# A change to a kernel

A Trainium2 kernel in raw Bass for eight cores. Each change is traced through the code before it is run; then its result is given, and at the end why.

## The inputs

From the reference program:

~~~python
D_MODEL = 2048
BATCH = 4
SEQ = 2048
DEPTH = 1
D_MIX = D_MODEL
HEAD_DIM = 64
D_ATTN = D_MIX // 2
N_Q_HEADS = D_ATTN // HEAD_DIM
N_KV_HEADS = 2
Q_PER_KV = N_Q_HEADS // N_KV_HEADS
D_KV = N_KV_HEADS * HEAD_DIM
WINDOW = 128
BLOCK = WINDOW
D_SGU = D_MIX - D_ATTN
SGU_GROUPS = 8
SGU_GROUP_DIM = D_SGU // SGU_GROUPS
CHUNK = 128
D_IN = D_ATTN + 2 * D_KV + D_ATTN + 3 * D_SGU
EPS = 1e-6
def setup_inputs(seed: int = 0) -> dict:
    key = jax.random.key(seed)
    ks = jax.random.split(key, 14)
    f32 = jnp.float32
    x = jax.random.normal(ks[0], (BATCH, SEQ, D_MODEL), f32)
    c = jax.random.normal(ks[1], (BATCH, D_MODEL), f32)
    norm_g = 1.0 + 0.05 * jax.random.normal(ks[2], (DEPTH, D_MODEL), f32)
    w_ada = 0.5 * D_MODEL ** -0.5 * jax.random.normal(ks[3], (DEPTH, D_MODEL, 3 * D_MODEL), f32)
    b_ada = 0.02 * jax.random.normal(ks[4], (DEPTH, 3 * D_MODEL), f32)
    w_in = D_MODEL ** -0.5 * jax.random.normal(ks[5], (DEPTH, D_MODEL, D_IN), f32)
    attn_sinks = 0.5 * jax.random.normal(ks[6], (DEPTH, N_Q_HEADS), f32)
    sgu_ln_g = 1.0 + 0.05 * jax.random.normal(ks[7], (DEPTH, D_SGU), f32)
    sgu_ln_b = 0.02 * jax.random.normal(ks[8], (DEPTH, D_SGU), f32)
    sgu_w = CHUNK ** -0.5 * jax.random.normal(ks[9], (DEPTH, SGU_GROUPS, CHUNK, CHUNK), f32)
    sgu_b = 1.0 + 0.1 * jax.random.normal(ks[10], (DEPTH, SGU_GROUPS, CHUNK), f32)
    w_out = D_MIX ** -0.5 * jax.random.normal(ks[11], (DEPTH, D_MIX, D_MODEL), f32)
    final_g = 1.0 + 0.05 * jax.random.normal(ks[12], (D_MODEL,), f32)
    return {"x": x, "c": c, "norm_g": norm_g, "w_ada": w_ada, "b_ada": b_ada,
            "w_in": w_in, "attn_sinks": attn_sinks, "sgu_ln_g": sgu_ln_g,
            "sgu_ln_b": sgu_ln_b, "sgu_w": sgu_w, "sgu_b": sgu_b, "w_out": w_out,
            "final_g": final_g}
~~~

## The kernel

This version passes the check below. Parts that the changes do not touch are left out, as marked.

~~~python
import numpy as np
import concourse.bass as bass
import concourse.mybir as mybir
from concourse.bass_utils import run_bass_kernel_spmd
F32 = mybir.dt.float32
BF16 = mybir.dt.bfloat16
U32 = mybir.dt.uint32
ALU = mybir.AluOpType
AF = mybir.ActivationFunctionType
AX = mybir.AxisListType
D = 2048
T = 1024
TH = T + 128
NB = 8
D_IN = 5376
EPS = 1e-6
NCORES = 8
NEG = -1e30
Q0, U0, K0, V0, V1, GA0, VS0, GS0, OUT0 = 0, 8, 16, 17, 18, 19, 27, 35, 43
NU = 32
SC0, SH0, CO0, GT0 = 0, 4, 8, 12
SHIFT_AT = {9: 4, 11: 5, 13: 6, 15: 7}
GATE_AT = {22: 12, 24: 13, 29: 14, 32: 15}
OUTS = [(b, h) for h in range(2) for b in range(3)] + [(b, h) for b in range(3, 8) for h in range(2)]
FIN = [max(j for j, o in enumerate(OUTS) if o[0] == b) for b in range(8)]
MIX_AT = {42: 0, 43: 1, 44: 2, 47: 3, 49: 4, 51: 5, 53: 6, 55: 7}
def unit(i):
    half, r = i // 16, i % 16
    return r // 4, 4 * half + r % 4
STEP_POS = [(int(20.5 + 0.7 * k), int((20.5 + 0.7 * k) % 1 * 16)) for k in range(10)]
STEP_POS += [(VS0 + k, 15) for k in range(8)]
STEP_POS += [(int(35.8 + 0.78 * k), int((35.8 + 0.78 * k) % 1 * 16)) for k in range(10)]
STEP_POS += [(OUT0 + k, 15) for k in range(7)]
def steps(g, ends):
    return [k for k, (sg, kc) in enumerate(STEP_POS) if sg == g and (kc == 15) == ends]
def pr(g):
    return g if g < 3 else (g + 1) % 2
def build_nc():
    nc = bass.Bass("TRN2", target_bir_lowering=False)
    def din(name, shape):
        return nc.dram_tensor(name, list(shape), F32, kind="ExternalInput").ap()
    x_d = din("x", [TH, D])
    c_d = din("c", [D])
    ng_d = din("norm_g", [D])
    wada_d = din("w_ada", [D, 3 * D])
    bada_d = din("b_ada", [3 * D])
    win_d = din("w_in", [D, D_IN])
# ... lines 48 to 55 left out
    y_d = nc.dram_tensor("y", [T, D], F32, kind="ExternalOutput").ap()
    def shaped(ap, dims):
        if len(dims) == 1:
            return ap
        names = "abcd"[:len(dims)]
        sizes = dict(zip(names, dims))
        return ap.rearrange("p (%s) -> p %s" % (" ".join(names), " ".join(names)), **sizes)
    def own(name, dims, dtype, parts=128):
        n = int(np.prod(dims))
        return shaped(nc.alloc_sbuf_tensor("sb_" + name, [parts, n], dtype)[:, :], dims)
    def arena(name, nbytes):
        return nc.alloc_sbuf_tensor(name, [128, nbytes // 4], F32)
    def part(ar, off, dims, dtype):
        n = int(np.prod(dims)) * (2 if dtype == BF16 else 4)
        base = ar[:, off // 4:(off + n) // 4]
        if dtype == BF16:
            base = base.bitcast(BF16)
        return shaped(base, dims)
    aT_a = arena("aT", 32768)
    aT = part(aT_a, 0, [16, T], BF16)
    xs = [part(aT_a, 8192 * i, [D], F32) for i in range(3)]
    xn = [part(aT_a, 24576 + 4096 * i, [D], BF16) for i in range(2)]
# ... lines 78 to 85 left out
    Wtmp = part(qT_a, 4096, [8, 128], F32)
    vn_a = arena("vn", 16384)
    vn = part(vn_a, 0, [8, 1024], BF16)
    sq = part(vn_a, 0, [D], BF16)
    bl = part(vn_a, 4096, [1024], F32)
# ... lines 91 to 95 left out
    V = own("V", [9, 128], BF16)
    gate_bc = own("gate_bc", [D], F32)
    R = own("R", [8, 128], F32)
    WT = own("WT", [8, 128], BF16)
    P = own("P", [3, 4, 132], BF16)
# ... lines 101 to 105 left out
    tnh = part(tnh_a, 0, [1024], F32)
    mixb = [part(mrow_a, 0, [1024], F32), tnh]
    ident = own("ident", [128], BF16)
    identf = own("identf", [128], F32)
# ... lines 110 to 125 left out
    cst = own("cst", [88], F32)
    cT, badaT, ngT, lgT = cst[:, 0:16], cst[:, 16:64], cst[:, 64:80], cst[:, 80:88]
    tT = own("tT", [16], F32)
    cs = own("cs", [16], BF16)
# ... lines 130 to 133 left out
    rstd = own("rstd", [16], F32)
    fss = own("fss", [8, 4], F32)
    fsum = own("fsum", [8], F32)
    frt = own("frt", [8], F32)
    frs = own("frs", [8], F32)
    mhalf = own("mhalf", [1], F32)
    lnst = own("lnst", [8, 16], F32)
    sinkb = own("sinkb", [16], F32)
    hp = own("hp", [1], F32)
    nmax = own("nmax", [3, 4], F32)
    den = own("den", [3, 4], F32)
    rden = own("rden", [3, 4], F32)
    pp = [nc.alloc_psum_tensor("pp%d" % i, [128, 1024], F32) for i in range(4)]
    def pair(i):
        return pp[i][:, :]
    def pair_bf(i):
        return pp[i][:, :].bitcast(BF16).rearrange("p (c t) -> p c t", t=128)
    def bank(i, a=0, b=512, p=(0, 128)):
        return pp[i // 2][p[0]:p[1], (i % 2) * 512 + a:(i % 2) * 512 + b]
    SC = pp[2][:, :].rearrange("p (h k) -> p h k", h=4)
    PT = bank(6).bitcast(BF16)[:, 0:512].rearrange("p (h q) -> p h q", h=4)
    PV = bank(7, 0, 256)
    def sl(i, n=128):
        return slice(i * n, i * n + n)
    def sem(name):
        return nc.alloc_semaphore(name)
    d_c, d_cst, d_w, d_hp, d_gb, d_fg = sem("d_c"), sem("d_cst"), sem("d_w"), sem("d_hp"), sem("d_gb"), sem("d_fg")
    d_x = [sem("d_x%d" % i) for i in range(3)]
    d_ring = [sem("d_ring%d" % i) for i in range(6)]
    d_xd = [sem("d_xd%d" % i) for i in range(3)]
    d_od = [sem("d_od%d" % i) for i in range(3)]
    pe_su, pe_xt, pe_ada, pe_mt, pe_g = sem("pe_setup"), sem("pe_xt"), sem("pe_ada"), sem("pe_modt"), sem("pe_group")
    pe_S, pe_T, pe_PV, pe_mix, pe_sel, pe_o = sem("pe_scores"), sem("pe_ptrans"), sem("pe_pv"), sem("pe_mix"), sem("pe_gatesel"), sem("pe_out")
    act_gr = sem("act_gaterow")
    act_su, act_sq, act_ev, act_mr, act_t = sem("act_setup"), sem("act_sq"), sem("act_hT"), sem("act_modrow"), sem("act_tanh")
    act_q, act_u, act_hs, act_k, act_e, act_fs = sem("act_q"), sem("act_u"), sem("act_shift"), sem("act_k"), sem("act_exp"), sem("act_fsq")
    dve_su, dve_xn, dve_ev, dve_mod, dve_h = sem("dve_setup"), sem("dve_xn"), sem("dve_hT"), sem("dve_mod"), sem("dve_h")
    dve_q, dve_k, dve_v, dve_ga, dve_gs, dve_u = sem("dve_q"), sem("dve_k"), sem("dve_v"), sem("dve_ga"), sem("dve_gs"), sem("dve_u")
    dve_hs, dve_cb, dve_qc, dve_us = sem("dve_shift"), sem("dve_corrcol"), sem("dve_qcorr"), sem("dve_ugate")
    dve_bs, dve_ag, dve_ln, pool_gt, dve_mx = sem("dve_bnstats"), sem("dve_bnaggr"), sem("dve_ln"), sem("pool_gate"), sem("dve_mixadd")
    dve_cp, dve_max, dve_rd, act_n, dve_pt, dve_at = sem("dve_sel"), sem("dve_max"), sem("dve_rden"), sem("act_norm"), sem("dve_pt"), sem("dve_attn")
    dve_m, dve_a, dve_fr, dve_o = sem("dve_outmul"), sem("dve_resid"), sem("dve_fsum"), sem("dve_y")
    pool_su, pool_rt, pool_rs, pool_e, pool_ln = sem("pool_setup"), sem("pool_rtmp"), sem("pool_rstd"), sem("pool_eps"), sem("pool_lnrstd")
    pool_mix, pool_ml, pool_a, pool_ft, pool_fr = sem("pool_mix"), sem("pool_mixlast"), sem("pool_resid"), sem("pool_ftmp"), sem("pool_frstd")
    def wcol(dram, c0, n=512):
        return dram[:, c0:c0 + n].rearrange("(k p) n -> p k n", p=128)
    XD = ((act_sq, 9), (dve_xn, 9))
    tiles = [("q0", 0, ()), ("sc0", 1, ()), ("sc1", 2, ()), ("sc2", 3, ()),
# ... lines 182 to 187 left out
             ("w0", 1, ((pe_g, GS0),)), ("w1", 2, ((pe_g, GS0),)), ("w2", 0, ((pe_g, GS0 + 4),)),
             ("w3", 3, ((pe_g, OUT0),))]
    tile_at = {}
    uses = [0] * 6
# ... lines 192 to 206 left out
    src_of["kv"] = wcol(win_d, 1024, 256)
    def emptied(e, g):
        if g < U0:
            e.wait_ge(*((act_q, g // 2 + 1) if g % 2 == 0 else (dve_q, g // 2 + 1)))
        elif g < K0:
            e.wait_ge(*((act_u, (g - U0) // 2 + 1) if g % 2 == 0 else (dve_u, (g - U0) // 2 + 1)))
        elif g == K0:
            e.wait_ge(act_k, 2)
            e.wait_ge(dve_k, 2)
        elif g == V0:
            e.wait_ge(act_k, 4)
            e.wait_ge(dve_v, 2)
        elif g == V1:
            e.wait_ge(dve_v, 3)
        elif g < VS0:
            e.wait_ge(dve_ga, g - GA0 + 1)
        elif g < GS0:
            e.wait_ge(dve_ln, g - VS0 + 1)
        elif g < OUT0:
            e.wait_ge(dve_gs, g - GS0 + 1)
        else:
            e.wait_ge(dve_m, 2 * (g - OUT0) + 2)
    def shifted(e, c):
        if c % 3 == 2:
            e.wait_ge(act_hs, c // 3 + 1)
        else:
            e.wait_ge(dve_hs, c + 1 - (c + 1) // 3)
    with nc.Block() as block:
        @block.sync
        def _(e):
            for b in range(9):
                if b >= 3:
                    e.wait_ge(act_sq, b - 2)
                    e.wait_ge(dve_xn, b - 2)
                e.dma_start(out=xs[b % 3], in_=x_d[sl(b), :]).then_inc(d_x[b % 3], 16)
                if b == 2:
                    e.dma_start(out=br[1:2, :], in_=sb_d.unsqueeze(0)).then_inc(d_cst, 16)
# ... lines 244 to 248 left out
            e.dma_start(out=gate_bc, in_=bada_d[2 * D:3 * D].partition_broadcast(128)).then_inc(d_gb, 16)
            e.wait_ge(pe_g, OUT0)
            for b in range(NB):
                if b >= 3:
                    e.wait_ge(d_od[b % 3], 16 * (b // 3))
                if b == 2:
                    e.wait_ge(d_ring[3], tile_at["w3"][1])
                e.dma_start(out=xd[b % 3], in_=x_d[sl(b + 1), :]).then_inc(d_xd[b % 3], 16)
                if b == 2:
                    e.dma_start(out=fg_bc, in_=fg_d.partition_broadcast(128)).then_inc(d_fg, 16)
                if b >= 2:
                    e.wait_ge(dve_o, b - 1)
                    e.dma_start(out=y_d[sl(b - 2), :], in_=xd[(b - 2) % 3]).then_inc(d_od[(b - 2) % 3], 16)
            e.wait_ge(dve_o, 7)
            e.dma_start(out=y_d[sl(6), :], in_=xd[0]).then_inc(d_od[0], 16)
            for q in range(4):
                e.wait_ge(dve_o, 8 + q)
                e.dma_start(out=y_d[sl(7), sl(q, 512)], in_=xd[1][:, sl(q, 512)]).then_inc(d_od[1], 16)
            e.wait_ge(d_od[0], 16 * 3)
            e.wait_ge(d_od[1], 16 * 2 + 64)
            e.wait_ge(d_od[2], 16 * 2)
        @block.gpsimd
        def _(e):
            def load(name):
                slot, _, free = tile_at[name]
                for s, v in free:
                    e.wait_ge(s, v)
                out = ring[slot]
                if name == "kv":
                    out = out[:, :, 0:256]
                e.dma_start(out=out, in_=src_of[name]).then_inc(d_ring[slot], 16)
# ... lines 280 to 303 left out
            for b in range(9):
                e.wait_ge(act_sq, b + 1)
                e.tensor_scalar(out=rtmp[:, b:b + 1], in0=ssq[:, b:b + 1], scalar1=1.0 / D, scalar2=EPS,
                                op0=ALU.mult, op1=ALU.add).then_inc(pool_rt, 1)
                e.wait_ge(pool_rt, b + 1)
                e.tensor_tensor(out=rstd[:, b:b + 1], in0=rtmp[:, b:b + 1], in1=mhalf, op=ALU.pow).then_inc(pool_rs, 1)
# ... lines 310 to 313 left out
            def gate(t):
                e.wait_ge(act_gr, t - GT0 + 1)
                e.wait_ge(d_gb, 16)
                o = gate_bc[:, sl(t - GT0, 512)]
                e.tensor_tensor(out=o, in0=o, in1=modrow[:, t % 2], op=ALU.add).then_inc(pool_gt, 1)
            for name in ("sc3", "q1", "u0", "u1", "sh0", "sh1", "sh2", "sh3", "kv", "ga0", "ga1", "g0", "g1", "vs0", "vs1"):
                load(name)
            gate(GT0)
            load("g2")
            gate(GT0 + 1)
            load("gs0")
            for b in range(NB):
                e.wait_ge(dve_ag, b + 1)
                e.tensor_scalar(out=lnst[:, b, 14:15], in0=lnst[:, b, 13:14], scalar1=1.0, scalar2=EPS,
                                op0=ALU.mult, op1=ALU.add).then_inc(pool_e, 1)
                e.wait_ge(pool_e, b + 1)
                e.tensor_tensor(out=lnst[:, b, 15:16], in0=lnst[:, b, 14:15], in1=mhalf, op=ALU.pow).then_inc(pool_ln, 1)
                if b == 2:
                    load("g3")
                    gate(GT0 + 2)
                if b == 5:
                    load("gs1")
                    gate(GT0 + 3)
            for name in ("w0", "w1", "w2", "w3"):
                load(name)
            def mix(b):
                e.wait_ge(dve_mx, b + 1)
                m = mixb[b % 2].rearrange("p (a b) -> p a b", a=8)
                n = 7 if b == 0 else 8
                e.wait_ge(dve_us, n)
                e.tensor_tensor(out=aT[:, 8:8 + n, sl(b)], in0=m[:, 0:n], in1=aT[:, 8:8 + n, sl(b)],
                                op=ALU.mult).then_inc(pool_mix, 1)
                if b == 0:
                    e.wait_ge(dve_us, 8)
                    e.tensor_tensor(out=aT[:, 15, sl(b)], in0=m[:, 7], in1=aT[:, 15, sl(b)],
                                    op=ALU.mult).then_inc(pool_ml, 1)
            def norm(b):
                e.wait_ge(dve_fr, b + 1)
                e.tensor_scalar(out=frt[:, b:b + 1], in0=fsum[:, b:b + 1], scalar1=1.0 / D, scalar2=EPS,
                                op0=ALU.mult, op1=ALU.add).then_inc(pool_ft, 1)
                e.wait_ge(pool_ft, b + 1)
                e.tensor_tensor(out=frs[:, b:b + 1], in0=frt[:, b:b + 1], in1=mhalf, op=ALU.pow).then_inc(pool_fr, 1)
            mix(0)
            for j, (b, h) in enumerate(OUTS):
                if OUT0 + j in MIX_AT:
                    mix(MIX_AT[OUT0 + j])
                for f in range(NB):
                    if FIN[f] == j - 1:
                        norm(f)
                e.wait_ge(d_xd[b % 3], 16 * (b // 3 + 1))
                for i in range(2):
                    n, bt = 2 * j + i, 2 * h + i
                    if n < 31:
                        e.wait_ge(dve_m, n + 1)
                        e.tensor_tensor(out=xd[b % 3][:, sl(bt, 512)], in0=xd[b % 3][:, sl(bt, 512)], in1=tmp[n % 2],
                                        op=ALU.add).then_inc(pool_a, 1)
            norm(7)
        @block.scalar
        def _(e):
            def copy(out, in_, scale=1.0):
                return e.activation(out=out, in_=in_, func=AF.Copy, scale=scale)
# ... lines 375 to 382 left out
            def square(b):
                e.wait_ge(d_x[b % 3], 16 * (b // 3 + 1))
                if b >= 1:
                    e.wait_ge(act_sq, b)
                e.activation(out=sq, in_=xs[b % 3], func=AF.Square, accum_out=ssq[:, b:b + 1]).then_inc(act_sq, 1)
            square(0)
            for b in range(9):
                if b < 8:
                    square(b + 1)
                e.wait_ge(pe_xt, b + 1)
                copy(hT[:, 0:8, sl(b)], pair_bf(b % 2)[:, 0:8, :]).then_inc(act_ev, 1)
                if b == 6:
                    e.wait_ge(pool_su, 16)
                    copy(WT, Wtmp, 0.5).then_inc(act_su, 1)
            e.wait_ge(pe_su, 4)
            copy(R.rearrange("p a b -> p (a b)"), pair(2), 0.5).then_inc(act_su, 1)
            def mod_row(t, src):
                e.wait_ge(pe_ada, t + 1)
                if t >= 2:
                    e.wait_ge(*((pe_mt, t - 1) if t < GT0 + 2 else (pool_gt, t - GT0 - 1)))
                copy(modrow[:, t % 2], src).then_inc(act_mr, 1)
            def add_shift(c):
                e.wait_ge(dve_mod, 16)
                e.wait_ge(pe_g, K0)
                e.activation(out=hT[:, c], in_=hT[:, c], func=AF.Identity, bias=modT[:, c:c + 1]).then_inc(act_hs, 1)
            for t in range(4):
                mod_row(t, bank(6))
            for g in range(0, U0, 2):
                e.wait_ge(pe_g, g + 1)
                copy(qT[:, g], pair(pr(g)), 0.125).then_inc(act_q, 1)
            for g in range(U0, K0):
                if g % 2 == 0:
                    e.wait_ge(pe_g, g + 1)
                    copy(aT[:, g], pair(pr(g))).then_inc(act_u, 1)
                if g in SHIFT_AT:
                    mod_row(SHIFT_AT[g], bank(6))
# ... lines 419 to 426 left out
            for half in range(2):
                copy(kdup[64 * half:64 * half + 64, 0, 128:TH], pp[pr(K0)][0:64, :]).then_inc(act_k, 1)
            mod_row(CO0 + 2, bank(6))
            mod_row(CO0 + 3, bank(4))
            e.wait_ge(pe_g, V0 + 1)
            for half in range(2):
                copy(kdup[64 * half:64 * half + 64, 0, 0:128], bank(2 * pr(V0), 0, 128, p=(0, 64))).then_inc(act_k, 1)
            def exps(i):
                if 1 <= i <= NU:
# ... lines 436 to 448 left out
            tan = 0
            for g in range(GA0, OUT0):
                for k in steps(g, False):
                    if g not in GATE_AT or STEP_POS[k][1] <= 9:
                        exps(k)
                if g in GATE_AT:
                    t = GATE_AT[g]
                    mod_row(t, bank(2 * (1 - pr(g))))
                    e.wait_ge(pe_sel, t - GT0 + 1)
                    copy(modrow[:, t % 2], bank(2 * (1 - pr(g)) + 1), 0.5).then_inc(act_gr, 1)
                    for k in steps(g, False):
                        if STEP_POS[k][1] > 9:
                            exps(k)
                if g < VS0 or g >= GS0:
                    e.wait_ge(pe_g, g + 1)
                    e.wait_ge(dve_ga, min(tan, 8))
                    if tan >= 9:
                        e.wait_ge(dve_us, tan - 8)
                    e.activation(out=tnh, in_=pair(pr(g)), func=AF.Tanh, scale=0.5).then_inc(act_t, 1)
                    tan += 1
                for k in steps(g, True):
                    exps(k)
            for j, (b, h) in enumerate(OUTS):
# ... lines 472 to 484 left out
        def _(e):
            def tt(out, in0, in1, op):
                return e.tensor_tensor(out=out, in0=in0, in1=in1, op=op)
            def cp(out, in_):
                return e.tensor_copy(out=out, in_=in_)
            def ts(out, in0, s1, s2, op0, op1):
                return e.tensor_scalar(out=out, in0=in0, scalar1=s1, scalar2=s2, op0=op0, op1=op1)
            def stt(out, in0, s, in1, op0, op1):
                return e.scalar_tensor_tensor(out=out, in0=in0, scalar=s, in1=in1, op0=op0, op1=op1)
            e.memset(neg0, 0.0)
# ... lines 495 to 499 left out
            e.wait_ge(act_su, 1)
            stt(cs, tT, 1.0, cT, ALU.add, ALU.mult).then_inc(dve_su, 1)
            e.wait_ge(dve_su, 4)
            cp(cact, cs.unsqueeze(2).broadcast_to([128, 16, 32])).then_inc(dve_su, 1)
            def normal(b):
                e.wait_ge(pool_rs, b + 1)
                if b >= 2:
                    e.wait_ge(pe_xt, b - 1)
                ts(xn[b % 2], xs[b % 3], rstd[:, b:b + 1], None, ALU.mult, ALU.bypass).then_inc(dve_xn, 1)
            normal(0)
            for b in range(9):
                if b < 8:
                    normal(b + 1)
                e.wait_ge(pe_xt, b + 1)
                cp(hT[:, 8:16, sl(b)], pair_bf(b % 2)[:, 8:16, :]).then_inc(dve_ev, 1)
                if b == 2:
                    e.wait_ge(pe_su, 2)
                    cp(Wtmp.rearrange("p a b -> p (a b)"), pair(2)).then_inc(dve_su, 1)
                if b == 7:
                    e.wait_ge(pe_su, 3)
                    e.wait_ge(d_cst, 32)
                    cp(br[0:1, :], pp[2][0:1, :]).then_inc(dve_su, 1)
            e.wait_ge(d_hp, 32)
            ts(neg0[:, 0:128], hp[:, 0:1].broadcast_to([128, 128]), -1.0, -NEG, ALU.add, ALU.mult).then_inc(dve_su, 1)
            def columns(t, col):
                e.wait_ge(pe_mt, t + 1)
                return stt(modT[:, col:col + 4], bank(7, col, col + 4), 0.5, badaT[:, col:col + 4], ALU.mult,
                           ALU.add).then_inc(dve_mod, 1)
            def shift(j):
                columns(SH0 + j, 4 * j)
                e.wait_ge(dve_mod, 8 + 2 * j + 1)
                cp(shc[:, 4 * j:4 * j + 4], modT[:, 4 * j:4 * j + 4].unsqueeze(2).broadcast_to([128, 4, 32])).then_inc(dve_mod, 1)
            for j in range(4):
                columns(SC0 + j, 16 + 4 * j)
                e.wait_ge(dve_mod, 2 * j + 1)
                stt(geff[:, 4 * j:4 * j + 4], modT[:, 16 + 4 * j:20 + 4 * j], 1.0, ngT[:, 4 * j:4 * j + 4],
                    ALU.add, ALU.mult).then_inc(dve_mod, 1)
                e.wait_ge(dve_mod, 2 * j + 2)
                e.wait_ge(act_ev, 9)
                e.wait_ge(dve_ev, 9)
                for c in range(4 * j, 4 * j + 4):
                    ts(hT[:, c], hT[:, c], geff[:, c:c + 1], None, ALU.mult, ALU.bypass).then_inc(dve_h, 1)
            for g in range(1, U0, 2):
                e.wait_ge(pe_g, g + 1)
                ts(qT[:, g], pair(pr(g)), 0.125, None, ALU.mult, ALU.bypass).then_inc(dve_q, 1)
            for g in range(U0, K0):
                if g % 2 == 1:
                    e.wait_ge(pe_g, g + 1)
                    cp(aT[:, g], pair(pr(g))).then_inc(dve_u, 1)
                if g in SHIFT_AT:
                    shift(SHIFT_AT[g] - SH0)
            e.wait_ge(pe_g, K0)
            for c in range(16):
                if c % 3 != 2:
                    ts(hT[:, c], hT[:, c], modT[:, c:c + 1], None, ALU.add, ALU.bypass).then_inc(dve_hs, 1)
            e.wait_ge(pe_mt, CO0 + 2)
            ts(qb, bank(7, 32, 40), 0.125, None, ALU.mult, ALU.bypass).then_inc(dve_cb, 1)
            e.wait_ge(dve_cb, 1)
            e.wait_ge(act_q, 4)
            for c in range(8):
                ts(qT[:, c], qT[:, c], qb[:, c:c + 1], None, ALU.add, ALU.bypass).then_inc(dve_qc, 1)
            e.wait_ge(pe_g, K0 + 1)
            for half in range(2):
                cp(kdup[64 * half:64 * half + 64, 1, 128:TH], pp[pr(K0)][64:128, :]).then_inc(dve_k, 1)
            e.wait_ge(pe_g, V0 + 1)
            for half in range(2):
                cp(kdup[64 * half:64 * half + 64, 1, 0:128], bank(2 * pr(V0), 0, 128, p=(64, 128))).then_inc(dve_k, 1)
            ts(V[:, 0:4].rearrange("p a b -> p (a b)"), bank(2 * pr(V0) + 1), 0.5, None, ALU.mult,
               ALU.bypass).then_inc(dve_v, 1)
            e.wait_ge(act_k, 4)
            ts(V[:, 8], bank(2 * pr(V0), 128, 256), 0.5, None, ALU.mult, ALU.bypass).then_inc(dve_v, 1)
            e.wait_ge(pe_g, V1 + 1)
            ts(V[:, 4:8].rearrange("p a b -> p (a b)"), bank(2 * pr(V1)), 0.5, None, ALU.mult,
               ALU.bypass).then_inc(dve_v, 1)
            e.wait_ge(pe_mt, CO0 + 4)
# ... lines 575 to 578 left out
            def select_max(i):
# ... lines 580 to 589 left out
                e.tensor_reduce(out=nmax[:, i % 3], in_=SC[:, :, 0:129], axis=AX.X, op=ALU.max,
                                negate=True).then_inc(dve_max, 1)
            def invert(i):
                e.wait_ge(act_e, 4 * i + 4)
                if i >= 3:
                    e.wait_ge(act_n, 4 * (i - 2))
                e.reciprocal(out=rden[:, i % 3], in_=den[:, i % 3]).then_inc(dve_rd, 1)
            def split(i):
                e.wait_ge(pe_T, i + 1)
                if i >= 2:
                    e.wait_ge(pe_PV, i - 1)
                tt(PTc[:, i % 2], PT, mjc_b, ALU.mult).then_inc(dve_pt, 1)
                tt(PTp[:, i % 2], PT, mjp_b, ALU.mult).then_inc(dve_pt, 1)
            def gated(i):
                ghp, n = unit(i)
                e.wait_ge(pe_PV, i + 1)
                e.wait_ge(dve_ga, 2 * ghp + 2)
                o = aT[:, 2 * ghp:2 * ghp + 2, sl(n)]
                tt(o, PV.rearrange("p (c q) -> p c q", c=2), o, ALU.mult).then_inc(dve_at, 1)
            def attend(s):
                if 0 <= s - 1 < NU:
                    invert(s - 1)
                if s < NU:
                    select_max(s)
                if 0 <= s - 3:
                    gated(s - 3)
                if 0 <= s - 2 < NU:
                    split(s - 2)
            def mix_add(g):
                b = MIX_AT[g]
                e.wait_ge(pe_mix, b + 1)
                if b == 1:
                    e.wait_ge(dve_us, 8)
                if b >= 2:
                    e.wait_ge(pool_mix, b - 1)
                    e.wait_ge(pool_ml, 1)
                p = 1 - pr(g)
                for c in range(8):
                    m = stt(mixb[b % 2][:, sl(c)], pp[p][:, sl(c)], lgT[:, c:c + 1], R[:, c], ALU.mult, ALU.add)
                m.then_inc(dve_mx, 1)
            tan = 0
            for g in range(GA0, OUT0):
                for k in steps(g, False):
                    attend(k)
                if g in MIX_AT:
                    mix_add(g)
                if g < VS0:
                    c = g - GA0
                    tan += 1
                    e.wait_ge(act_t, tan)
                    stt(aT[:, c], tnh, 1.0, pair(pr(g)), ALU.add, ALU.mult).then_inc(dve_ga, 1)
                elif g < GS0:
                    b = g - VS0
                    e.wait_ge(pe_g, g + 1)
                    for h in range(2):
                        e.bn_stats(out=lnst[:, b, 6 * h:6 * h + 6], in_=bank(2 * pr(g) + h)).then_inc(dve_bs, 1)
                    e.wait_ge(dve_bs, 2 * b + 2)
                    e.bn_aggr(out=lnst[:, b, 12:14], in_=lnst[:, b, 0:12]).then_inc(dve_ag, 1)
                    e.wait_ge(pool_ln, b + 1)
                    ts(vn[:, b], pair(pr(g)), lnst[:, b, 12:13], lnst[:, b, 15:16], ALU.subtract, ALU.mult).then_inc(dve_ln, 1)
                else:
                    c = g - GS0
                    tan += 1
                    e.wait_ge(act_t, tan)
                    stt(tnh, tnh, 1.0, pair(pr(g)), ALU.add, ALU.mult).then_inc(dve_gs, 1)
                    e.wait_ge(dve_gs, c + 1)
                    stt(aT[:, 8 + c], aT[:, 8 + c], ub[:, c:c + 1], tnh, ALU.add, ALU.mult).then_inc(dve_us, 1)
                for k in steps(g, True):
                    attend(k)
            def out_scale(j, i):
                n, bt = 2 * j + i, 2 * OUTS[j][1] + i
                e.wait_ge(pe_o, n + 1)
                e.wait_ge(pool_gt, 4)
                if n >= 2:
                    e.wait_ge(pool_a, n - 1)
                tt(tmp[n % 2], bank(2 * pr(OUT0 + j) + i), gate_bc[:, sl(bt, 512)], ALU.mult).then_inc(dve_m, 1)
            def norm_sum(b):
                e.wait_ge(act_fs, 2 * FIN[b] + 2)
                e.tensor_reduce(out=fsum[:, b:b + 1], in_=fss[:, b], axis=AX.X, op=ALU.add).then_inc(dve_fr, 1)
            for j in range(16):
                for f in range(NB):
                    if FIN[f] == j - 1:
                        norm_sum(f)
                if OUT0 + j in MIX_AT:
                    mix_add(OUT0 + j)
                out_scale(j, 0)
                out_scale(j, 1)
                for k in steps(OUT0 + j, True):
                    attend(k)
                for f in range(NB):
                    if FIN[f] == j - 1:
                        e.wait_ge(pool_fr, f + 1)
                        e.wait_ge(d_fg, 16)
                        o = xd[f % 3]
                        stt(o, o, frs[:, f:f + 1], fg_bc, ALU.mult, ALU.mult).then_inc(dve_o, 1)
            e.wait_ge(dve_m, 32)
            tt(xd[1][:, sl(3, 512)], xd[1][:, sl(3, 512)], tmp[1], ALU.add).then_inc(dve_a, 1)
            norm_sum(7)
            e.wait_ge(pool_fr, 8)
            for q in range(4):
                o = xd[1][:, sl(q, 512)]
                stt(o, o, frs[:, 7:8], fg_bc[:, sl(q, 512)], ALU.mult, ALU.mult).then_inc(dve_o, 1)
        @block.tensor
        def _(e):
            def mm(out, lhs, rhs, start, stop):
                return e.matmul(out, lhsT=lhs, rhs=rhs, start=start, stop=stop)
            def tile(name):
                slot, count, _ = tile_at[name]
                e.wait_ge(d_ring[slot], count)
                return ring[slot]
# ... lines 700 to 707 left out
            for b in range(9):
# ... lines 709 to 712 left out
                for c in range(16):
                    t = e.transpose(out=pair_bf(b % 2)[:, c, :], in_=xn[b % 2][:, sl(c)], identity=ident)
                t.then_inc(pe_xt, 1)
                if b == 2:
                    e.wait_ge(d_w, 16)
                    for g in range(8):
                        t = e.transpose(out=pp[2][:, sl(g)], in_=Wnat[:, g], identity=identf)
                    t.then_inc(pe_su, 1)
                if b == 6:
                    e.wait_ge(pool_su, 16)
                    for h in range(2):
                        m = mm(bank(4 + h, 0, 512, p=(0, 1)), onec,
                               Wtmp[:, 4 * h:4 * h + 4].rearrange("p a b -> p (a b)"), True, True)
                    m.then_inc(pe_su, 1)
            e.wait_ge(dve_su, 7)
            for g in range(8):
                m = mm(pp[2][:, sl(g)], bl[0:2, sl(g)], br[0:2, sl(g)], True, True)
            m.then_inc(pe_su, 1)
            def row(name, lhs, b):
                w = tile(name)
                for kc in range(16):
                    r = 32 * (kc % 4)
                    m = mm(bank(b, 0, 512, p=(r, r + 32)), lhs[:, kc], w[:, kc], kc < 4, kc >= 12)
                m.then_inc(pe_ada, 1)
            def cols(t, col):
                e.wait_ge(act_mr, t + 1)
                for j in range(4):
                    m = mm(bank(7, col + j, col + j + 1), modrow[:, t % 2, sl(j)], selmat[:, 0:1], True, True)
                m.then_inc(pe_mt, 1)
            wq = None
            for j in range(4):
# ... lines 744 to 749 left out
                if j == 0:
                    wq = tile("q0")
                    e.wait_ge(act_ev, 9)
                    e.wait_ge(dve_ev, 9)
                    e.wait_ge(act_su, 3)
                for g in range(3):
                    for kc in range(4 * j, 4 * j + 4):
                        e.wait_ge(dve_h, kc + 1)
                        for h in range(2):
                            m = mm(bank(2 * g + h), wq[:, kc, sl(g)], hT[:, kc, 128 + h * 512:640 + h * 512],
                                   kc == 0, kc == 15)
                    if j == 3:
                        m.then_inc(pe_g, 1)
            def scores(i):
                ghp, n = unit(i)
                g, c0 = ghp // 2, 2 * ghp
                if i >= 1:
                    e.wait_ge(act_e, 4 * i)
                if n == 0:
                    for b in range(2):
                        mm(SC[:, 2 * b:2 * b + 2], ident, neg0.unsqueeze(1).broadcast_to([128, 2, 256]), True, False)
                for c in range(2):
                    for r in range(2):
                        rows = slice(64 * r, 64 * r + 64)
                        m = mm(SC[:, 2 * r + c, :], qT[rows, c0 + c, sl(n)], kdup[rows, g, n * 128:n * 128 + 256],
                               n > 0, n > 0 or c == 1)
                m.then_inc(pe_S, 1)
            def turn(i):
                e.wait_ge(act_n, 4 * i + 4)
                if i >= 1:
                    e.wait_ge(dve_pt, 2 * i)
                for k in range(4):
                    t = e.transpose(out=PT[:, k, :], in_=P[:, i % 3, k, 0:128], identity=ident)
                t.then_inc(pe_T, 1)
            def values(i):
                ghp, n = unit(i)
                g = ghp // 2
                e.wait_ge(dve_pt, 2 * i + 2)
                if i >= 1:
                    e.wait_ge(dve_at, i)
                for kb, src in ((0, PTp), (1, PTc)):
                    for r in range(2):
                        m = mm(PV[64 * r:64 * r + 64, :], V[:, n + kb, 64 * g:64 * g + 64],
                               src[:, i % 2, 2 * r:2 * r + 2].rearrange("p a b -> p (a b)"), kb == 0, kb == 1)
                m.then_inc(pe_PV, 1)
            def attend(s):
                if 0 <= s - 3:
                    values(s - 3)
                if 0 <= s - 2 < NU:
                    turn(s - 2)
                if s < NU:
                    scores(s)
            def beside(g, kc):
                if g == K0:
                    if kc == 2:
                        row("u0", shc, 6)
                    if kc == 6:
                        e.wait_ge(dve_mod, 15)
                        cols(CO0, 32)
                    if kc == 9:
                        cols(CO0 + 1, 36)
                    if kc == 12:
                        row("u1", shc, 4)
                if g < K0 and g - 1 in SHIFT_AT and kc == 4:
                    t = SHIFT_AT[g - 1]
                    e.wait_ge(dve_mod, 7 + 2 * (t - SH0))
                    cols(t, 4 * (t - SH0))
                if g in GATE_AT and kc == 9:
                    emptied(e, g - 1)
                    row("g%d" % (GATE_AT[g] - GT0), cact, 2 * (1 - pr(g)))
                for k in steps(g, kc == 15):
                    if kc == STEP_POS[k][1]:
                        attend(k)
                if g in GATE_AT and kc == 13:
                    t = GATE_AT[g]
                    e.wait_ge(act_mr, t + 1)
                    mm(bank(2 * (1 - pr(g)) + 1), selmat, modrow[:, t % 2], True, True).then_inc(pe_sel, 1)
                if g in MIX_AT and kc == (4 if g < OUT0 else 12):
                    b, p = MIX_AT[g], 1 - pr(g)
                    emptied(e, g - 1)
                    for c in range(8):
                        m = mm(pp[p][:, sl(c)], vn[:, b, sl(c)], WT[:, c], True, True)
                    m.then_inc(pe_mix, 1)
            def begin(g):
                emptied(e, g - 3 if g < 5 else g - 2)
                if g - 1 in GATE_AT:
                    e.wait_ge(act_gr, GATE_AT[g - 1] - GT0 + 1)
                if g - 1 in MIX_AT:
                    e.wait_ge(dve_mx, MIX_AT[g - 1] + 1)
            def fm(g, name, j):
                w = tile(name)
                begin(g)
                for kc in range(16):
                    if g == K0:
                        shifted(e, kc)
                    for h in range(2):
                        m = mm(bank(2 * pr(g) + h), w[:, kc, sl(j)], hT[:, kc, 128 + h * 512:640 + h * 512],
                               kc == 0, kc == 15)
                    if kc < 15:
                        beside(g, kc)
                m.then_inc(pe_g, 1)
                beside(g, 15)
            for g in range(3, U0):
                fm(g, "q%d" % (g // 4), g % 4)
            for g in range(U0, K0):
                fm(g, "u%d" % ((g - U0) // 4), g % 4)
                if g in SHIFT_AT:
                    t = SHIFT_AT[g]
                    e.wait_ge(act_mr, t)
                    row("sh%d" % (t - SH0), cact, 6)
            e.wait_ge(dve_mod, 13)
            cols(SH0 + 3, 12)
            e.wait_ge(dve_mod, 16)
            emptied(e, 2)
            row("q0", shc, 4)
            row("q1", shc, 5)
            e.wait_ge(act_mr, CO0)
            fm(K0, "kv", 0)
            w = tile("kv")
            begin(V0)
            p = pr(V0)
            for kc in range(16):
                mm(bank(2 * p, 0, 128), w[:, kc, 0:128], hT[:, kc, 0:128], kc == 0, kc == 15)
            def vblock(b, out):
                for kc in range(16):
                    m = mm(out, hT[:, kc, sl(b)], w[:, kc, 128:256], kc == 0, kc == 15)
                return m
            for b in range(4):
# ... lines 878 to 882 left out
            for b in range(4, 8):
                m = vblock(b, bank(2 * pr(V1), 128 * (b - 4), 128 * (b - 3)))
            m.then_inc(pe_g, 1)
            cols(CO0 + 3, 44)
            for g in range(GA0, VS0):
                fm(g, "ga%d" % ((g - GA0) // 4), (g - GA0) % 4)
                if g == GA0:
                    e.wait_ge(dve_qc, 8)
                    e.wait_ge(dve_su, 8)
            wv = [tile("vs0"), tile("vs1")]
            for g in range(VS0, GS0):
                b, p = g - VS0, pr(g)
                begin(g)
                for kc in range(16):
                    for h in range(2):
                        m = mm(bank(2 * p + h), hT[:, kc, 128 + b * 128:256 + b * 128], wv[h][:, kc], kc == 0, kc == 15)
                    if kc < 15:
                        beside(g, kc)
                m.then_inc(pe_g, 1)
                beside(g, 15)
            for g in range(GS0, OUT0):
                fm(g, "gs%d" % ((g - GS0) // 4), (g - GS0) % 4)
            for j, (b, h) in enumerate(OUTS):
                g = OUT0 + j
                begin(g)
                e.wait_ge(dve_at, 13 + b if b < 4 else 25 + b)
                for t in range(2):
                    w = tile("w%d" % (2 * h + t))
                    for kc in range(16):
                        if t == 0 and kc == 8:
                            e.wait_ge(pool_mix, b + 1)
                        if t == 0 and b == 0 and kc == 15:
                            e.wait_ge(pool_ml, 1)
                        m = mm(bank(2 * pr(g) + t), aT[:, kc, sl(b)], w[:, kc], kc == 0, kc == 15)
                        if t == 0 and kc < 15:
                            beside(g, kc)
                    m.then_inc(pe_o, 1)
                beside(g, 15)
    return nc
_MASKS = None
def _masks(has_prev):
    j = np.arange(128)[:, None]
    i = np.arange(128)[None, :]
    mp = (j > i).astype(np.float32)
    mc = (j <= i).astype(np.float32)
    m0 = mp * (1.0 if has_prev else 0.0)
    return np.ascontiguousarray(np.stack([m0, mp, mc], axis=1).reshape(128, 3 * 128))
def kernel(x, c, norm_g, w_ada, b_ada, w_in, attn_sinks, sgu_ln_g, sgu_ln_b, sgu_w, sgu_b, w_out, final_g):
    x = np.asarray(x, np.float32)
    B, S, _ = x.shape
    shared = {
        "norm_g": np.ascontiguousarray(np.asarray(norm_g, np.float32)[0]),
        "w_ada": np.ascontiguousarray(np.asarray(w_ada, np.float32)[0]),
        "b_ada": np.ascontiguousarray(np.asarray(b_ada, np.float32)[0]),
        "w_in": np.ascontiguousarray(np.asarray(w_in, np.float32)[0]),
        "sinks": np.ascontiguousarray(np.asarray(attn_sinks, np.float32)[0]),
        "ln_g": np.ascontiguousarray(np.asarray(sgu_ln_g, np.float32)[0]),
        "ln_b": np.ascontiguousarray(np.asarray(sgu_ln_b, np.float32)[0]),
# ... lines 941 to 966 left out
~~~

## The check

Each version is built for the chip and then run in the instruction-level simulator with its race detector on. The run must end, and the outputs must be finite and agree with the reference within bounds. A version can fail by a data race, a semaphore race, a deadlock, NaN or inf, wrong values, a read of memory that it has not written, or a refusal by the build. The simulator fills memory that was never written with NaN and refuses most reads of bytes that still belong to an earlier tile.

## Change 1, to the kernel above

~~~diff
--- before.py
+++ after.py
@@ -23,7 +23,7 @@
 GATE_AT = {22: 12, 24: 13, 29: 14, 32: 15}
 OUTS = [(b, h) for h in range(2) for b in range(3)] + [(b, h) for b in range(3, 8) for h in range(2)]
 FIN = [max(j for j, o in enumerate(OUTS) if o[0] == b) for b in range(8)]
-MIX_AT = {42: 0, 43: 1, 44: 2, 47: 3, 49: 4, 51: 5, 53: 6, 55: 7}
+MIX_AT = {40: 0, 43: 1, 44: 2, 47: 3, 49: 4, 51: 5, 53: 6, 55: 7}
 def unit(i):
     half, r = i // 16, i % 16
     return r // 4, 4 * half + r % 4
@@ -152,7 +152,8 @@
         return pp[i // 2][p[0]:p[1], (i % 2) * 512 + a:(i % 2) * 512 + b]
     SC = pp[2][:, :].rearrange("p (h k) -> p h k", h=4)
     PT = bank(6).bitcast(BF16)[:, 0:512].rearrange("p (h q) -> p h q", h=4)
-    PV = bank(7, 0, 256)
+    PV = bank(6, 256, 512)
+    MX = bank(7)
     def sl(i, n=128):
         return slice(i * n, i * n + n)
     def sem(name):
@@ -337,7 +338,7 @@
             for name in ("w0", "w1", "w2", "w3"):
                 load(name)
             def mix(b):
-                e.wait_ge(dve_mx, b + 1)
+                e.wait_ge(dve_mx, 2 * b + 2)
                 m = mixb[b % 2].rearrange("p (a b) -> p a b", a=8)
                 n = 7 if b == 0 else 8
                 e.wait_ge(dve_us, n)
@@ -615,24 +616,24 @@
                     gated(s - 3)
                 if 0 <= s - 2 < NU:
                     split(s - 2)
-            def mix_add(g):
-                b = MIX_AT[g]
-                e.wait_ge(pe_mix, b + 1)
+            def mix_add(b, h):
+                e.wait_ge(pe_mix, 2 * b + h + 1)
                 if b == 1:
                     e.wait_ge(dve_us, 8)
                 if b >= 2:
                     e.wait_ge(pool_mix, b - 1)
                     e.wait_ge(pool_ml, 1)
-                p = 1 - pr(g)
-                for c in range(8):
-                    m = stt(mixb[b % 2][:, sl(c)], pp[p][:, sl(c)], lgT[:, c:c + 1], R[:, c], ALU.mult, ALU.add)
+                for c in range(4):
+                    o = 4 * h + c
+                    m = stt(mixb[b % 2][:, sl(o)], MX[:, sl(c)], lgT[:, o:o + 1], R[:, o], ALU.mult, ALU.add)
                 m.then_inc(dve_mx, 1)
             tan = 0
             for g in range(GA0, OUT0):
                 for k in steps(g, False):
                     attend(k)
                 if g in MIX_AT:
-                    mix_add(g)
+                    mix_add(MIX_AT[g], 0)
+                    mix_add(MIX_AT[g], 1)
                 if g < VS0:
                     c = g - GA0
                     tan += 1
@@ -670,10 +671,10 @@
                 for f in range(NB):
                     if FIN[f] == j - 1:
                         norm_sum(f)
-                if OUT0 + j in MIX_AT:
-                    mix_add(OUT0 + j)
-                out_scale(j, 0)
-                out_scale(j, 1)
+                for h in range(2):
+                    if OUT0 + j in MIX_AT:
+                        mix_add(MIX_AT[OUT0 + j], h)
+                    out_scale(j, h)
                 for k in steps(OUT0 + j, True):
                     attend(k)
                 for f in range(NB):
@@ -799,6 +800,13 @@
                     turn(s - 2)
                 if s < NU:
                     scores(s)
+            def mix(b, h):
+                if b or h:
+                    e.wait_ge(dve_mx, 2 * b + h)
+                for c in range(4):
+                    o = 4 * h + c
+                    m = mm(MX[:, sl(c)], vn[:, b, sl(o)], WT[:, o], True, True)
+                m.then_inc(pe_mix, 1)
             def beside(g, kc):
                 if g == K0:
                     if kc == 2:
@@ -824,18 +832,12 @@
                     t = GATE_AT[g]
                     e.wait_ge(act_mr, t + 1)
                     mm(bank(2 * (1 - pr(g)) + 1), selmat, modrow[:, t % 2], True, True).then_inc(pe_sel, 1)
-                if g in MIX_AT and kc == (4 if g < OUT0 else 12):
-                    b, p = MIX_AT[g], 1 - pr(g)
-                    emptied(e, g - 1)
-                    for c in range(8):
-                        m = mm(pp[p][:, sl(c)], vn[:, b, sl(c)], WT[:, c], True, True)
-                    m.then_inc(pe_mix, 1)
+                if g in MIX_AT and g < OUT0 and kc in (2, 8):
+                    mix(MIX_AT[g], kc // 8)
             def begin(g):
                 emptied(e, g - 3 if g < 5 else g - 2)
                 if g - 1 in GATE_AT:
                     e.wait_ge(act_gr, GATE_AT[g - 1] - GT0 + 1)
-                if g - 1 in MIX_AT:
-                    e.wait_ge(dve_mx, MIX_AT[g - 1] + 1)
             def fm(g, name, j):
                 w = tile(name)
                 begin(g)
@@ -914,6 +916,8 @@
                         if t == 0 and b == 0 and kc == 15:
                             e.wait_ge(pool_ml, 1)
                         m = mm(bank(2 * pr(g) + t), aT[:, kc, sl(b)], w[:, kc], kc == 0, kc == 15)
+                        if kc == 4 and g in MIX_AT:
+                            mix(MIX_AT[g], t)
                         if t == 0 and kc < 15:
                             beside(g, kc)
                     m.then_inc(pe_o, 1)
~~~

### Trace

1. The diff, hunk by hunk.
 - `MIX_AT`: mix block 0 moves from group 42 to 40.
 - `PV` moves from bank 7 columns 0-255 to bank 6 columns 256-511; new `MX = bank(7)`.
 - Pool `mix`: waits `dve_mx` at 2b+2.
 - DVE `mix_add(b, h)`: four columns per half, from MX; one `dve_mx` per half, two per block.
 - DVE groups before OUT0: both halves run back to back.
 - DVE output loop: half h goes before `out_scale(j, h)`.
 - PE: new `mix(b, h)`, one `pe_mix` per half.
 - `beside`: old mix block removed with `emptied(e, g - 1)`; new calls at kc 2 and 8.
 - `begin`: the `dve_mx` wait is removed.
 - PE output loop: `mix(MIX_AT[g], t)` at kc 4 of each t.

2. Semaphore counts. PE `mix(0,0)` has no wait; `mix(0,1)` waits `dve_mx` 1; `mix(3,0)` waits 6; `mix(7,1)` waits 15. DVE half (b,h) waits `pe_mix` 2b+h+1: 1 first, 7 for (3,0), 16 last. Pool waits 2, 8 and 16. Each MX overwrite therefore follows completion of the previous half's read. Each semaphore has one incrementing engine, so these counts agree.

3. Can group 40 deadlock? Its step is k=24: 35.8 + 0.78·6 = 40.48, so kc 7. DVE runs `attend(24)` before `mix_add(0, 0)`. PE issues `mix(0,0)` at kc 2, `attend(24)` at kc 7 and `mix(0,1)` at kc 8, which waits `dve_mx` 1. Everything DVE needs beforehand has been issued by kc 7. No cycle there.

4. Can the output loop deadlock? At j=0, PE issues mix(1,0), ends t=0 with `pe_o` 1, then issues mix(1,1) at t=1. DVE does mix_add(1,0), out_scale(0,0), mix_add(1,1), out_scale(0,1): the same order. Pool `mix(1)` waits `dve_mx` 4 before its adds of j=0; the `pool_a` wait begins only at n=2. At j=1, out_scale(1,0) needs `pool_a` 1, which comes from Pool's j=0 adds, before Pool's `mix(2)`. At the last mix, j=12 (group 55), out_scale(12,0) needs `pool_a` 23, from Pool's j=11. No cycle.

5. Are operands ready at group 40? `mix(0,0)` reads `vn[:, 0]`; `begin(36)` already waited `emptied(34)`, that is `dve_ln` 8. DVE writes `mixb[0]`, in `mrow_a`, judged by its name to be where the gate rows sit. Pool's last `gate(GT0 + 3)` precedes its `pool_ln` 7 and 8, and DVE waited `pool_ln` 8 in group 34. For b=1, `tnh` is guarded by `dve_us` 8. These orders hold.

6. Do the removed waits expose the group pairs? The old mix wrote `pp[1 - pr(g)]`, which is why `emptied(e, g - 1)` and the `dve_mx` wait in `begin` existed. MX is in pp[3], and groups from 3 on use pp[0] and pp[1]. Those guards have nothing left to protect. Bank 7's older users, such as the `cols` results, are read by DVE long before it reaches `dve_ln` 8.

7. Accumulation in bank 6. `values` starts with kb=0 on partitions 0-63 and 64-127, then adds kb=1. The Trainium skill's PSUM page says a start clears bits, not data, over the bank for the quadrants written; a 2-byte transpose likewise clears the bank's bits. No transpose falls between the kb=0 and kb=1 matmuls, and PT never accumulates. PT uses 512 bf16, which is fp32 columns 0-255, so bytes are disjoint from PV. Values remain right.

8. PT and PV share a bank, so does anything let PE write it while DVE reads it? `values(i)` waits `dve_pt` 2i+2 and `dve_at` i, so earlier splits and gated reads are done. `split(i)` waits `pe_T` i+1; the next PE write, `values(i)`, waits for that split. The remaining pair is `turn(s-2)` against `gated(s-3)`.

9. `turn(i)` waits `act_n` 4i+4 and `dve_pt` 2i; it has no `dve_at` wait. PE `attend(s)` issues values(s-3), turn(s-2), scores(s). DVE issues invert(s-1), select_max(s), gated(s-3), split(s-2). For s=10, the reduction in select_max reads `SC` from scores(10), which PE issued after turn(8); the wait itself is in lines left out, but the read needs it. Matmuls complete in program order, so turn(8) is finished before gated(7). The pair is ordered while s < 32.

10. What holds at s=32? `if s < NU` skips both scores and select_max. STEP_POS has 10+8+10+7 = 35 entries, and k=32 sits at (OUT0+4, 15). PE runs values(29), incrementing `pe_PV` to 30, then turn(30), which waits `act_n` 124 and `dve_pt` 60. DVE runs invert(31), then gated(29), which waits `pe_PV` 30 and reads bank 6, then split(30).

11. Could another wait order these two? `dve_pt` 60 comes from split(29), in DVE's attend(31), before gated(29). The exps lines are partly left out, but unit 30's reciprocal also comes from attend(31), so normalising it needs no gated(29). In the other direction, invert(31) waits `act_e` 128 from scores(31), issued one step before turn(30). The preceding `out_scale(4, 1)` waits `pe_o` 10, also issued before turn(30). Neither access is ordered against the other. The same gap recurs at s=33 with turn(31) and gated(30). Formerly the read was in bank 7 and the write in bank 6.

12. Disjoint bytes do not excuse this. The Trainium skill's PSUM page says a TensorE write and a VectorE access in the same bank and quadrant collide even at different columns, and asks for semaphores by bank. Both accesses cover all four quadrants.

13. Forecast: counts, liveness and arithmetic hold, while the drain of the attention pipeline has an unordered same-bank pair in bank 6: the transposes of turn(30) against gated(29)'s read. The scale work ahead of the DVE read may separate them in time, but no semaphore does, so a data race report is the likeliest first failure.

Verdict before the run: it fails with a data race (chance of passing: 23 in 100).

### Result

The version failed with a data race.

~~~text
PsumBankConflict: PSUM bank conflict (core 0): DVE READ(pp3) and the earlier PE WRITE(pp3) both use PSUM bank 6, partitions 0-31, and nothing orders them: the earlier instruction is PE instruction #2518 and engine DVE is only synchronized with PE instructions through #2514.
Prior Instruction I-5112 :  PE Matmult out=[dt.bfloat16@pp3_set+384:[[2048, 128], [1, 128]]] in=[dt.bfloat16@sb_ident_set:[[128, 128], [1, 128]], dt.bfloat16@sb_P_set+396:[[1584, 128], [1, 128]]] start_tensor_calc=True stop_tensor_calc=True is_transpose=True tile_size=(128, 128) tile_position=(0, 0)  update:S[pe_ptrans]++1
Current Instruction I-1974 : DVE TensorTensor out=[dt.bfloat16@aT_set+6784:[[16384, 128], [1024, 2], [1, 128]]] in=[dt.float32@pp3_set+256:[[1024, 128], [1, 256]], dt.bfloat16@aT_set+6784:[[16384, 128], [1024, 2], [1, 128]]] op=AluOpType.mult  update:S[dve_attn]++1
~~~

## Trying a fix

Steps 10 and 11 found it: PE #2518 is turn(30)'s last transpose, writing PT, and the DVE read is gated(29). DVE is ordered only through #2514, the last matmul of values(29). gated(i) must wait for turn(i + 1); making turn wait dve_at at every step would deadlock through select_max.

~~~diff
--- before.py
+++ after.py
@@ -605,4 +605,5 @@
                 ghp, n = unit(i)
                 e.wait_ge(pe_PV, i + 1)
+                e.wait_ge(pe_T, min(i + 2, NU))
                 e.wait_ge(dve_ga, 2 * ghp + 2)
                 o = aT[:, 2 * ghp:2 * ghp + 2, sl(n)]
~~~

gated(29) now waits pe_T 31 and gated(30) waits 32; after turn(31) no transpose remains, and values(i + 1) already waits dve_at. The new risk is a stall, but split(i + 1) makes the same wait directly afterwards, and no printed wait makes turn(i + 1) need gated(i). A second fault could still hide in the MX exchange or the left-out lines; the recounted waits make that unlikely. Chance of passing: 88 in 100.

The patched version passed the check.

The pass confirms that the added `pe_T` wait orders `gated` after the next turn and that the waits of the patched version end; it was not run on a chip. The wait cures the fault and keeps the change. In the drain it gives up overlap of `gated(29)` and `gated(30)` with the next transposes. The same line covers s=33, the other place. The deadlock of the rejected alternative rests on `select_max`'s left-out wait, and was not run.

## Why change 1 failed

The rule is from the Trainium skill's PSUM page: a TensorE write and a VectorE access in one bank and quadrant collide when they overlap in time, even at different columns, so such a pair needs an order even where its bytes are disjoint.

Before the change `PV = bank(7, 0, 256)` kept the gated read in bank 7 and the transposes in bank 6, so the drain needed no wait between them. On a chip an overlap raises PSUM_COLLISION with wrong read data; whether these two meet in time is not run.

The trace in hindsight. Steps 10 and 11 decided it, and the run settled the race forecast of step 13. Step 9 rested on the wait in the left-out lines of `select_max`, step 11 on the left-out lines of `exps`, and step 5 placed `mixb[0]` by a buffer name. The same gap at s=33 holds by the code, but the run stopped at the first; the patched version orders both. The failing version was not run to its end; the liveness of steps 3 and 4 is borne out by the patched version, which keeps those lines and passed.

To carry over. When a PSUM operand moves into a bank that another stage of a software pipeline writes, check every pair of accesses by two engines by bank and quadrant rather than by bytes, and repeat the check for the drain iterations, where a guarded stage that supplied the ordering no longer runs.
